# A change to a kernel

A Trainium2 kernel in raw Bass. Each change is traced through the code before it is run; then its result is given, and at the end why.

## The inputs

From the reference program:

~~~python
D_MODEL = 1024
BATCH = 1
SEQ = 1024
DEPTH = 1
DEC_BATCH = 8
DEC_SEQ = 8
PAST_LEN = 8192
PAGE_SIZE = 128
HEAD_DIM = 64
N_RET_HEADS = 8
N_ATT_HEADS = 8
RET_WIDTH = N_RET_HEADS * HEAD_DIM
ATT_WIDTH = N_ATT_HEADS * HEAD_DIM
MIX_WIDTH = RET_WIDTH + ATT_WIDTH
W_IN_COLS = 4 * RET_WIDTH + 3 * ATT_WIDTH
RET_CHUNK = 128
DIL_PATTERNS = ((128, 1), (512, 4), (2048, 16))
MAX_WINDOW = 2048
ATT_BLOCK = 128
N_BUCKETS = 32
MAX_DISTANCE = 2048
ROPE_BASE = 10000.0
D_FF = -(-8 * D_MODEL // (3 * 256)) * 256
NORM_EPS = 1e-6
GN_EPS = 1e-5
kernel_name = 'hymba_retention_dilated_swa_decoder_step'
_drawn_inputs = setup_inputs
def setup_inputs(seed: int = 0) -> dict:
    key = jax.random.key(seed)
    ks = jax.random.split(key, 20)
    f32 = jnp.float32
    L = min(MAX_WINDOW, PAST_LEN)
    nrm = lambda k, shape, s: jax.random.normal(k, shape, f32) * s
    gain = lambda k, shape: 1.0 + 0.05 * jax.random.normal(k, shape, f32)
    return {
        'x_prompt': nrm(ks[0], (BATCH, SEQ, D_MODEL), 1.0),
        'x_sample': nrm(ks[1], (DEC_BATCH, DEC_SEQ, D_MODEL), 1.0),
        'state_ret': nrm(ks[2], (DEPTH, DEC_BATCH, N_RET_HEADS, HEAD_DIM, HEAD_DIM), 1.0),
        'cache_k_win': nrm(ks[3], (DEPTH, DEC_BATCH, L, N_ATT_HEADS, HEAD_DIM), 1.0),
        'cache_v_win': nrm(ks[4], (DEPTH, DEC_BATCH, L, N_ATT_HEADS, HEAD_DIM), 1.0),
        'rel_bias': nrm(ks[5], (N_BUCKETS, N_ATT_HEADS), 0.5),
        'w_in': nrm(ks[6], (DEPTH, D_MODEL, W_IN_COLS), D_MODEL ** -0.5),
        'g_ret': gain(ks[7], (DEPTH, N_RET_HEADS, HEAD_DIM)),
        'w_out': nrm(ks[8], (DEPTH, MIX_WIDTH, D_MODEL), MIX_WIDTH ** -0.5),
        'g_pre_mix': gain(ks[9], (DEPTH, D_MODEL)),
        'g_post_mix': gain(ks[10], (DEPTH, D_MODEL)),
        'g_pre_ffn': gain(ks[11], (DEPTH, D_MODEL)),
        'g_post_ffn': gain(ks[12], (DEPTH, D_MODEL)),
        'w_gu': nrm(ks[13], (DEPTH, D_MODEL, 2 * D_FF), D_MODEL ** -0.5),
        'w_down': nrm(ks[14], (DEPTH, D_FF, D_MODEL), D_FF ** -0.5),
    }
def setup_inputs(seed=0):
    import zlib
    import numpy as np
    out = dict(_drawn_inputs(seed))
    spreads = {}
    factors = {}
    for name, (base, spread) in spreads.items():
        noise = np.random.default_rng([zlib.crc32(name.encode()), seed]).standard_normal(out[name].shape)
        drawn = base * np.exp(spread * noise) if base else spread * noise
        out[name] = __import__('jax').numpy.asarray(drawn.astype(out[name].dtype))
    for name, factor in factors.items():
        out[name] = (out[name] * factor).astype(out[name].dtype)
    return out
~~~

## The kernel

This version passes the check below. Parts that the changes do not touch are left out, as marked.

~~~python
import numpy as np
from contextlib import ExitStack
import concourse.bass as bass
from concourse import mybir
F32 = mybir.dt.float32
F32R = mybir.dt.float32r
ALU = mybir.AluOpType
ACT = mybir.ActivationFunctionType
AXX = mybir.AxisListType.X
D_MODEL, SEQ, DEC_B, DEC_T, PAST = 1024, 1024, 8, 8, 8192
HD, NH, NPAIR = 64, 8, 4
WID = NH * HD
ZC = 7 * WID
L = 2048
# ... lines 15 to 19 left out
TT = PT + 1
# ... lines 21 to 42 left out
def shape_constants():
# ... lines 44 to 48 left out
    pos[PT, 128 - NS:] = PAST + np.arange(NS) % DEC_T
# ... lines 50 to 58 left out
    age[PT, 128 - NS:] = np.arange(NS) % DEC_T + 1
# ... lines 60 to 65 left out
    same = (n[:, None] // DEC_T == n[None, :] // DEC_T)
    c["c_mask_s"] = (same & (n[None, :] >= n[:, None])).astype(np.float32)
    c["c_last_s"] = np.exp(DEC_T * np.repeat(lg[None], NS, 0)).astype(np.float32)
    c["c_chunk_s"] = np.exp(DEC_T * pairs).astype(np.float32)
    c["c_bmask"] = (n[:, None] // DEC_T == np.arange(DEC_B)[None]).astype(np.float32)
# ... lines 71 to 75 left out
    rows += [np.where(p < DEC_T, L + p, 10 * L)]
    rows = np.stack(rows)
    dist = L + np.arange(DEC_T)[None, :, None] - rows[:, None, :]
    by_t = np.zeros((9, N_BUCKETS + 1, STILES * 128), np.float32)
    by_t[:DEC_T] = pattern_rows(dist.transpose(1, 0, 2)).reshape(N_BUCKETS + 1, DEC_T, -1).transpose(1, 0, 2)
    c["c_dist_s"] = by_t.reshape(3, 3 * (N_BUCKETS + 1), -1).transpose(1, 0, 2)
    c["c_whose"] = np.repeat(np.eye(3, dtype=np.float32), N_BUCKETS + 1, 0)
    return {k: np.ascontiguousarray(v) for k, v in c.items()}
def copy_windows(eng, A, kept, row, n):
    flat = lambda name: A[name][0].rearrange("b l h d -> b (l h d)")
# ... lines 86 to 91 stand in the diff
    for _ in range(n):
        pe.matmul(bank, x, w, start=True, stop=True)
def spread(ap, shape):
    return ap.unsqueeze(2).broadcast_to(shape)
TAB_ROWS = 128
ORDER = (2, 0, 1, 3, 4, 5, 6)
ROTATED, GATED, SCALED = (1, 2), 3, 4
# ... lines 99 to 104 left out
        self.A, self.base = A, nc.sbuf_base
# ... lines 106 to 120 left out
def in_projection(nc, A, z, h_hi, h_lo, ident, kept, tab_row, tab, ret):
    GROUPS = ZC // WID
    HK = KT // 2
# ... lines 124 to 126 left out
    at = lambda k, t: TT * k + t
    pooled = lambda k: k in ROTATED or k == GATED
    high_at = lambda t: slice(t * 128, t * 128 + 128) if t < PT else slice(SEQ + NS, SEQ + 2 * NS)
    low_at = lambda t: slice(t * 128, t * 128 + 128) if t < PT else slice(SEQ, SEQ + NS)
    with ExitStack() as ctx:
        sb = lambda n, s, d=F32: ctx.enter_context(nc.sbuf_tensor(n, s, d))
        ps = lambda n, s: ctx.enter_context(nc.psum_tensor(n, s, F32))
        sem = lambda n: nc.alloc_semaphore("p1_" + n)
# ... lines 135 to 155 left out
        turned, hg_ready, hi_ready, lo_ready = map(sem, ("turned", "hg_ready", "hi_ready", "lo_ready"))
        w_hi_ready, w_lo_ready = sem("w_hi_ready"), sem("w_lo_ready")
        z_done, z_evac, part_ready, pool_out = sem("z_done"), sem("z_evac"), sem("part_ready"), sem("pool_out")
# ... lines 159 to 168 left out
        with nc.Block() as block:
# ... lines 170 to 226 left out
            def _(pool):
# ... lines 228 to 234 left out
                def finish(k, t):
                    n, m = at(k, t), at(k - 1, t)
                    pool.wait_ge(z_evac, n + 1)
                    if k in ROTATED:
                        pool.tensor_tensor(part[:, n % 2], part[:, n % 2], turned_part[:, n % 2],
                                           ALU.add).then_inc(part_ready, 1)
# ... lines 241 to 248 left out
                for t in range(TT):
                    n = tile_rows(t)
                    for q in range(2):
                        pool.wait_ge(hi_ready, 2 * t + q + 1)
                        ks = slice(HK * q, HK * q + HK)
                        dst = (h_lo if t < PT else h_hi)[:, ks, low_at(t)]
                        pool.tensor_tensor(dst, hg[:, q, :, 0:n], h_hi[:, ks, high_at(t)].bitcast(F32),
# ... lines 256 to 264 stand in the diff
                    act.wait_ge(x_landed[t % 2], 16 * (t // 2 + 1))
                    act.activation(squares[t % 2][own(t)], xt[t % 2][own(t)], ACT.Square,
                                   accum_out=stat[own(t), 0, t:t + 1]).then_inc(squared, 1)
                def split_weights(k, q):
# ... lines 269 to 272 left out
                def take_low(k):
                    n = at(k, PT)
                    act.wait_ge(z_done, n + 1)
                    if k > 0:
                        act.wait_ge(z_evac, at(k - 1, PT) + 1)
                    act.copy(sums[NS:128, :], z_ps[n % 3][0:NS, :]).then_inc(sample_low, 1)
                def evacuate(k, t):
# ... lines 280 to 288 left out
                    if k == GATED:
                        act.wait_ge(z_evac, n)
                        act.wait_ge(pool_out, at(k - 1, t) - 1)
                        act.activation(part[own(t), n % 2].rearrange("p h d -> p (h d)"), src, ACT.Silu, scale=rstd).then_inc(z_evac, 1)
                    elif k == SCALED:
                        act.wait_ge(share_ready, 1)
                        act.activation(out_slot(act, k, t)[own(t)], src, ACT.Copy, scale=stat[own(t), 3, t:t + 1]).then_inc(z_evac, 1)
                    else:
                        act.activation(out_slot(act, k, t)[own(t)], src, ACT.Copy, scale=rstd).then_inc(z_evac, 1)
# ... lines 298 to 323 left out
            def _(dve):
                def mean(t):
                    dve.wait_ge(squared, t + 1)
                    dve.tensor_scalar(stat[:, 1, t:t + 1], stat[:, 0, t:t + 1], 1.0 / D_MODEL, EPS,
                                      ALU.mult, ALU.add).then_inc(mean_ready, 1)
# ... lines 329 to 454 left out
class DistanceTables:
    K, KEYS = N_BUCKETS + 1, STILES * 128
    rows = staticmethod(lambda g: 66 if g == 2 else 99)
    def __init__(self, nc, ctx, A, tab, bias_p, bias_s):
        sb = lambda n, s, d=F32: ctx.enter_context(nc.sbuf_tensor(n, s, d))
        sem = lambda n: nc.alloc_semaphore("p0_" + n)
        self.A, self.tab, self.bias_p, self.bias_s = A, tab, bias_p, bias_s
# ... lines 462 to 508 left out
def retention(nc, A, z, mix, ident, ret, state_p, tab, bias_p, bias_s, kept_on, stored, sout_ready, ahead):
    with ExitStack() as ctx:
        sb = lambda n, s, d=F32: ctx.enter_context(nc.sbuf_tensor(n, s, d))
        ps = lambda n, s: ctx.enter_context(nc.psum_tensor(n, s, F32))
        sem = lambda n: nc.alloc_semaphore("p2_" + n)
# ... lines 514 to 551 left out
        with nc.Block() as block:
# ... lines 553 to 578 left out
            def _(pool):
# ... lines 580 to 584 left out
                def late(t):
# ... lines 586 to 809 left out
def prompt_attention(nc, A, z, mix_t, bias, ident, q_n, k_n, qk_landed, clear, ahead, second_keys, spare, retained, state_s, S_out, sout_ready):
    UNITS, LAST = NPAIR * PT, NPAIR * PT - 1
# ... lines 812 to 823 left out
    with ExitStack() as ctx:
        sb = lambda n, s, d=F32: ctx.enter_context(nc.sbuf_tensor(n, s, d))
        ps = lambda n, s: ctx.enter_context(nc.psum_tensor(n, s, F32))
        sem = lambda n: nc.alloc_semaphore("p3_" + n)
# ... lines 828 to 1063 left out
def sample_attention(nc, A, z, mix_t, bias_s, ident, K, V_first, q_n, K_landed, V_landed, q_landed, out, w_b):
    RING, GROUPS, EARLY_KEYS = 4, 3, 7
# ... lines 1066 to 1078 left out
    with ExitStack() as ctx:
        sb = lambda n, s, d=F32: ctx.enter_context(nc.sbuf_tensor(n, s, d))
        ps = lambda n, s: ctx.enter_context(nc.psum_tensor(n, s, F32))
        sem = lambda n: nc.alloc_semaphore("p4_" + n)
# ... lines 1083 to 1278 left out
PIECE = 4 * D_MODEL
HELD = KT // 2
class Layout:
# ... lines 1282 to 1285 left out
    LATE = M_SPLIT + 4 * PIECE
# ... lines 1287 to 1289 left out
    BLOCK, SUM = PIECE // 2, 4 * 4 * 384
# ... lines 1291 to 1297 left out
    RAW_D = S4 + 2 * SUM
    T_GU = RAW_D + 2 * PIECE
    STAT = T_GU + 2 * BLOCK
    S2, S3 = LATE, LATE + 2 * SUM
    T_LAST = SMALL + 640
    SPARE = H
# ... lines 1304 to 1323 left out
        at = lambda n, s, o, d=F32: nc.alloc_sbuf_tensor_at(n, s, d, offset=o)
        self.A, self.mix, self.mix_t = A, mix, mix_t
# ... lines 1326 to 1356 left out
class OutProjection:
    def __init__(self, nc, ctx, A, x_mid, h, ident, inputs, w_b):
        at = lambda n, s, o, d=F32: nc.alloc_sbuf_tensor_at(n, s, d, offset=o)
        ps = lambda n, s: ctx.enter_context(nc.psum_tensor(n, s, F32))
        sem = lambda n: nc.alloc_semaphore("p5_" + n)
        self.A, self.x_mid, self.h, self.ident, self.inputs, self.w_b = A, x_mid, h, ident, inputs, w_b
        self.m_hi = at("m_hi", [128, 2, KT, 128], Layout.M_SPLIT, F32R)
        self.m_lo = at("m_lo", [128, 2, KT, 128], Layout.M_SPLIT + 2 * PIECE, F32R)
        late = lambda n, s, i: at(n, s, Layout.LATE + i * PIECE)
# ... lines 1366 to 1381 left out
    HK = KT // 2
# ... lines 1383 to 1584 left out
class Count:
    GROUPS = D_FF // 256
# ... lines 1587 to 1590 left out
    CHAINS = 2 * (GROUPS - 1)
    chain = staticmethod(lambda g, h: 2 * (g - 1) + h)
    first = staticmethod(lambda sub, h, q: 4 * sub + 2 * h + q)
    @classmethod
    def gate_up(cls, g, h, i):
        return cls.FIRST + cls.PER * (g - 1) + (12 + i if h else i if i < 4 else i + 4)
# ... lines 1597 to 1603 left out
    def made(cls, g, h, j):
        return 6 + 26 * (g - 1) + (15 + j if h else j if j < 6 else j + 4) + 1
# ... lines 1606 to 1609 left out
    def stepped(cls, s, pair=3):
        p, g = divmod(s, cls.GROUPS)
        n = 6 + 26 * (cls.GROUPS - 1) + (cls.GROUPS + 3) * p + (4 if s >= cls.SUMMED_AT else 0) + g + 1
        return n + pair if g == cls.GROUPS - 1 else n
    @classmethod
    def ended(cls, pair):
        return cls.stepped(cls.GROUPS * P3 - 1) + pair + 1
    @classmethod
    def used(cls, n):
        if n < cls.FIRST:
            return 3 if n < 4 else 6
        if n < cls.END:
# ... lines 1622 to 1624 left out
            return cls.made(g, 1, cls.CLOSES[r - 12]) if r >= 12 else cls.made(g, 0, cls.CLOSES[r if r < 4 else r - 4])
        m = n - cls.END
        if 2 * cls.SUMMED_AT <= m < 2 * cls.SUMMED_AT + 4:
            return cls.summed(cls.GROUPS - 1, m - 2 * cls.SUMMED_AT)
        return cls.stepped((m if m < 2 * cls.SUMMED_AT else m - 4) // 2)
def out_and_ffn(nc, A, z, x_mid, h, f_d, wt_d, ident, kept, inputs, w_b):
    HK, SUB, GROUPS = KT // 2, 2, Count.GROUPS
# ... lines 1632 to 1640 stand in the diff
        Count.gate_up, Count.down, Count.made, Count.summed, Count.stepped, Count.ended)
    with ExitStack() as ctx:
        at = lambda n, s, o, d=F32: nc.alloc_sbuf_tensor_at(n, s, d, offset=o)
        ps = lambda n, s: ctx.enter_context(nc.psum_tensor(n, s, F32))
        out = OutProjection(nc, ctx, A, x_mid, h, ident, inputs, w_b)
        sem = lambda n: nc.alloc_semaphore("p6_" + n)
# ... lines 1647 to 1652 left out
        raw_d = at("raw_d", [128, SUB, D_MODEL], Layout.RAW_D)
        t2, t3, t4 = (at(n, [128, HK, 128], o) for n, o in (("t2", Layout.T_GU + Layout.BLOCK), ("t3", Layout.T_GU), ("t4", Layout.T_LAST)))
# ... lines 1655 to 1662 left out
        f_sums = [at(f"f_sum{i}", [128, 512], Layout.SPARE + i * Layout.BLOCK) for i in range(4)]
        t_down = [at(f"t_down{i}", [128, 512], o) for i, o in enumerate(
# ... lines 1665 to 1681 left out
        raw_landed, step_landed = [sem(f"raw_landed{i}") for i in range(2)], [sem(f"step_landed{i}") for i in range(4)]
        last_landed, x_landed = [sem(f"last_landed{i}") for i in range(2)], [sem(f"x_landed{i}") for i in range(2)]
        (first_landed, down_landed, g_landed, f_stored, f_sum_stored, t_stored, y_stored) = map(
            sem, ("first_landed", "down_landed", "g_landed", "f_stored", "f_sum_stored", "t_stored", "y_stored"))
        (half_set, s2_formed, s_formed, s3_formed, s_hi_ready, s3_hi_ready, s_ready, s3_ready) = map(
            sem, ("half_set", "s2_formed", "s_formed", "s3_formed", "s_hi_ready", "s3_hi_ready", "s_ready", "s3_ready"))
        (hi_ready, lo_ready, t_ready, done, held_ready, silu_ready, c_ready, f_ready, f_s_hi, f_s_ready, f_sum_ready,
         t_down_ready) = map(sem, ("hi_ready", "lo_ready", "t_ready", "done", "held_ready", "silu_ready", "c_ready", "f_ready",
                                   "f_s_hi", "f_s_ready", "f_sum_ready", "t_down_ready"))
# ... lines 1691 to 1697 left out
        part_of = lambda hh, q, sub: raw[hh][:, HK * q:HK * q + HK, 128 * sub:128 * sub + 128]
        f_cols = {0: ((0, 384, 0),), 1: ((512, 384, 0),), 2: ((384, 128, 0), (896, 192, 128))}
        c_cols = lambda c: slice(CHUNKS[c][0], CHUNKS[c][0] + CHUNKS[c][1])
        early, late = slice(512, 1024), slice(0, 512)
        def gate_up_source(g, hh, i):
            return (part_of(hh, 0, 0), part_of(hh, 1, 0), t2[:, :, :], part_of(hh, 0, 1), t3[:, :, :], part_of(hh, 0, 0),
                    t4[:, :, :], part_of(hh, 1, 1))[i]
# ... lines 1705 to 1722 left out
        with nc.Block() as block:
            @block.sync
            def _(sp):
# ... lines 1726 to 1730 left out
                def load_gate_up(g, hh):
                    if g == 1:
                        sp.wait_ge(lo_ready, Count.FIRST)
                    else:
                        sp.wait_ge(lo_ready, gate_up(g - 1, hh, 7) + 1)
                    c = hh * D_FF + 256 * g
                    sp.dma_start(raw[hh][:, :, :], w_gu[:, :, c:c + 256]).then_inc(raw_landed[hh], 16)
                def load_down(g):
                    if g:
                        sp.wait_ge(t_down_ready, 4 * g)
                        sp.wait_ge(lo_ready, down(g - 1, 3) + 1)
                    sp.dma_start(raw_d[:, :, :], A["w_down"][0, 256 * g:256 * g + 256, :].rearrange("(s p) n -> p s n", p=128)
                                 ).then_inc(down_landed, 16)
                def store_f(g):
                    sp.wait_ge(f_ready, 6 * g + 6)
                    for p, sub, cols in ((P1, 0, late), (P2, 1, late), (P4, 1, early)):
                        sp.dma_start(f_d[p, g], f[:, sub, cols]).then_inc(f_stored, 16)
                def store_f_sums(g):
                    for n, p in enumerate((P5, P6, P3, P7)):
                        sp.wait_ge(f_sum_ready, 4 * g + n + 1)
                        sp.dma_start(f_d[p, g], f_sums[n][:, :]).then_inc(f_sum_stored, 16)
                def store_t(g):
                    for n in range(4):
                        sp.wait_ge(t_down_ready, 4 * g + n + 1)
                        sp.dma_start(wt_d[n, g], t_down[n][:, :]).then_inc(t_stored, 16)
                def load_operands(p, g, dst, landed):
                    if p in (P1, P2, P4):
                        sp.wait_ge(f_stored, 48 * g + 48)
                    else:
                        sp.wait_ge(f_sum_stored, 64 * g + 64)
# ... lines 1761 to 1764 left out
                    else:
                        sp.wait_ge(t_stored, 64 * g + 64)
                        sp.dma_start(dst[:, 1, :], wt_d[{P7: 0, P6: 1, P4: 2, P5: 3}[p], g]).then_inc(landed, 16)
                def load_step(s):
                    if s < 4:
                        sp.wait_ge(lo_ready, gate_up(LAST, s // 2, 7) + 1)
                    else:
                        sp.wait_ge(lo_ready, Count.step(s - 4) + 2)
                    load_operands(s // GROUPS, s % GROUPS, raw_step[s % 4], step_landed[s % 4])
                def load_last(g):
                    if g >= 2:
                        sp.wait_ge(last_lo_ready, 2 * g - 2)
                    else:
                        sp.wait_ge(done, made(LAST, 1, 10))
# ... lines 1779 to 1785 left out
                for hh in range(2):
                    c = hh * D_FF + 128
                    sp.dma_start(raw[hh][:, :, 128:256], w_gu[:, :, c:c + 128]).then_inc(raw_landed[hh], 16)
                out.store_last(sp)
                load_down(0)
# ... lines 1791 to 1796 stand in the diff
                        load_gate_up(g + 1, 0)
# ... lines 1798 to 1817 stand in the diff
                sp.wait_ge(c_ready, 3 * Count.CHAINS)
                sp.dma_start(g_post[:, :], A["g_post_ffn"][0].partition_broadcast(128)).then_inc(g_landed, 16)
                load_x(0)
                load_x(1)
# ... lines 1822 to 1831 left out
                        load_x(i + 2)
                sp.wait_ge(y_stored, 16 * TT)
            @block.gpsimd
            def _(pool):
# ... lines 1836 to 1880 stand in the diff
                    pool.tensor_tensor(s_rest[2][:, :, :], *lo, ALU.subtract).then_inc(s3_formed, 1)
                    pool.wait_ge(s3_formed, 2)
                    pool.tensor_tensor(s_sum[2][:, :, :], s_sum[2][:, :, :], s_rest[2][:, :, :], ALU.add).then_inc(s3_formed, 1)
                def root(i):
# ... lines 1885 to 1891 left out
                pool.wait_ge(out.lo_ready, out.half(PT, 1))
                out.all_stored(pool)
                difference_of_rows()
                for n, (p_out, s_out) in enumerate((("k_prompt", "ks_sample"), ("v_prompt", "vs_sample"))):
                    cols = slice((5 + n) * WID, (6 + n) * WID)
# ... lines 1897 to 1925 stand in the diff
            @block.scalar
            def _(act):
                def split(n):
                    if n >= RING:
                        act.wait_ge(done, Count.used(n - RING))
                    if n < Count.FIRST:
                        if n < 4:
                            act.wait_ge(first_landed, 64)
                        else:
                            act.wait_ge(raw_landed[n // 2 % 2], 16)
                    act.copy(in_slot(slot_hi, n), source(n)).then_inc(hi_ready, 1)
                def split_ahead(n):
                    if n < Count.END:
                        g, r = (n - Count.FIRST) // Count.PER + 1, (n - Count.FIRST) % Count.PER
                        if 4 <= r < 8:
                            act.wait_ge(down_landed, 16 * g)
                        else:
                            hh, i = r // 12, r - 12 if r >= 12 else r if r < 4 else r - 4
                            act.wait_ge(raw_landed[hh], 16 * g + 16)
                            if i in (2, 4, 5, 6):
                                act.wait_ge(t_ready, 4 * Count.chain(g, hh) + {4: 1, 2: 2, 6: 3, 5: 4}[i])
                    else:
                        m = n - Count.END
                        if 2 * Count.SUMMED_AT <= m < 2 * Count.SUMMED_AT + 4:
                            act.wait_ge(down_landed, 16 * GROUPS)
# ... lines 1951 to 1956 left out
                def unit(u):
                    sub, c = divmod(u, 3)
                    n = CHUNKS[c][1]
                    act.wait_ge(done, u + 1)
                    act.activation(silu[:, sub, c_cols(c)], gate_ps[u % 2][:, 0:n], ACT.Silu).then_inc(silu_ready, 1)
                def sample_high(g, sub):
                    act.wait_ge(f_ready, 6 * g + ((3, 6) if g == 0 else (2, 5))[sub])
                    if g:
                        act.wait_ge(done, summed(g - 1, 3))
                    act.copy(f_s[:, sub, 0:NS], f[:, sub, SEQ:NTOK]).then_inc(f_s_hi, 1)
                def hold(g, hh, k):
                    c = Count.chain(g, hh)
                    act.wait_ge(done, made(g, hh, (0, 4, 6)[k]))
# ... lines 1970 to 1972 left out
                def silu_of_sum(g, k, sub, chunk):
                    act.wait_ge(c_ready, 3 * Count.chain(g, 0) + k + 1)
                    cols = silu[:, sub, c_cols(chunk)]
                    act.activation(cols, cols, ACT.Silu).then_inc(silu_ready, 1)
                def silu_of_bank(g, j, product, bank, sub, chunk):
                    act.wait_ge(done, made(g, 0, product))
                    act.wait_ge(f_ready, 6 * g)
                    act.activation(silu[:, sub, c_cols(chunk)], bank[:, 0:CHUNKS[chunk][1]], ACT.Silu).then_inc(silu_ready, 1)
                def copy_pairs(product, first, tiles, cols):
                    for i in range(4):
                        act.wait_ge(done, stepped(GROUPS * product + LAST, i))
                        act.copy(y[tiles[i]][:, cols], pair_a[i]).then_inc(y_copied, 1)
                def split_last(m):
                    g = m // 2
                    act.wait_ge(last_landed[g % 2], 32 * (g // 2) + 32)
                    if m == 0:
                        act.wait_ge(f_sum_stored, 64 * GROUPS)
# ... lines 1990 to 2063 left out
                for s in range(STEPS):
                    if s == Count.SUMMED_AT:
                        for m in range(4):
                            split_ahead(down(LAST, m) + LEAD)
                        act.wait_ge(done, summed(LAST, 3))
                        act.wait_ge(f_stored, 48 * GROUPS)
                        act.wait_ge(f_sum_ready, 4 * GROUPS)
# ... lines 2071 to 2078 left out
                    if s == GROUPS * P1 + LAST:
                        copy_pairs(P1, 0, LATE_TILES, slice(0, 512))
                    if s == GROUPS * P6 + LAST:
                        copy_pairs(P6, 4, LATE_TILES, slice(512, 1024))
                    if s == GROUPS * P7 + LAST:
                        act.wait_ge(t_stored, 64 * GROUPS)
                        copy_pairs(P7, 8, EARLY_TILES, slice(512, 1024))
                    if s == GROUPS * P4 + LAST:
                        copy_pairs(P4, 12, EARLY_TILES, slice(0, 512))
# ... lines 2088 to 2090 left out
            def _(dve):
                def low(n):
                    dve.wait_ge(hi_ready, n + 1)
                    dve.tensor_tensor(in_slot(slot_lo, n), source(n), in_slot(slot_hi, n).bitcast(F32), ALU.subtract).then_inc(lo_ready, 1)
# ... lines 2095 to 2097 left out
                def times(g, j, bank, sub, chunk):
# ... lines 2099 to 2102 left out
                    x.then_inc(f_ready, 1)
                def unit(u):
                    times(0, u, up_ps[u % 2], *divmod(u, 3))
                def sample_low_part(g, sub):
                    dve.wait_ge(f_s_hi, 2 * g + sub + 1)
                    dve.tensor_tensor(f_s[:, sub, NS:128], f[:, sub, SEQ:NTOK], f_s[:, sub, 0:NS].bitcast(F32),
                                      ALU.subtract).then_inc(f_s_ready, 1)
                def add_gate(g, k, product, sub, chunk):
                    dve.wait_ge(done, made(g, 0, product))
                    dve.wait_ge(held_ready, 3 * Count.chain(g, 0) + (1, 3, 2)[k])
                    dve.tensor_tensor(silu[:, sub, c_cols(chunk)], chain_b[:, 0:384], held[:, (0, 2, 1)[k], :], ALU.add).then_inc(c_ready, 1)
                def add_up(g, k, product, j, sub, chunk):
                    to = slice(f_cols[chunk][0][0], f_cols[chunk][0][0] + 384)
                    c = Count.chain(g, 1)
                    dve.wait_ge(done, made(g, 1, product))
                    dve.wait_ge(held_ready, 3 * c + (1, 3, 2)[k])
                    dve.tensor_tensor(f[:, sub, to], chain_b[:, 0:384], held[:, (0, 2, 1)[k], :], ALU.add).then_inc(c_ready, 1)
# ... lines 2120 to 2125 stand in the diff
                        dve.wait_ge(y_copied, copied + i + 1)
                        cols = slice(0, 512) if product == P2 else slice(512, 1024)
                        dve.tensor_tensor(y[tiles[i]][:, cols], y[tiles[i]][:, cols], pair_b[i], ALU.add).then_inc(y_added, 1)
                def low_last(m):
                    dve.wait_ge(last_hi_ready, m + 1)
                    dve.tensor_tensor(last_lo[m][:, :], raw_last[m // 2 % 2][:, m % 2, :], last_hi[m][:, :].bitcast(F32),
                                      ALU.subtract).then_inc(last_lo_ready, 1)
                def finish(i):
# ... lines 2134 to 2136 left out
                    dve.tensor_scalar(stat[rows, 1, t:t + 1], stat[rows, 0, t:t + 1], 1.0 / D_MODEL, EPS,
                                      ALU.mult, ALU.add).then_inc(mean_ready, 1)
# ... lines 2139 to 2143 left out
                    dve.tensor_tensor(y[t][rows, :], y[t][rows, :], x_m[i % 2][rows, :], ALU.add).then_inc(y_ready, 1)
                def sums_of_rows():
                    (a21, a22), (a21_lo, a22_lo) = ((part[0, 1][:, :, :].bitcast(F32), part[1, 1][:, :, :].bitcast(F32)) for part in (h.hi, h.lo))
                    dve.tensor_tensor(s_sum[0][:, :, :], a21, a22, ALU.add).then_inc(s2_formed, 1)
                    dve.tensor_tensor(s_rest[0][:, :, :], a21_lo, a22_lo, ALU.add).then_inc(s2_formed, 1)
                    dve.wait_ge(s2_formed, 2)
                    dve.tensor_tensor(s_sum[0][:, :, :], s_sum[0][:, :, :], s_rest[0][:, :, :], ALU.add).then_inc(s2_formed, 1)
                def less_first_rows():
# ... lines 2152 to 2154 left out
                    dve.tensor_tensor(s_rest[1][:, :, :], s_sum[0][:, :, :], a11, ALU.subtract).then_inc(s2_formed, 1)
                    dve.wait_ge(s2_formed, 4)
                    dve.tensor_tensor(s_sum[1][:, :, :], s_rest[1][:, :, :], a11_lo, ALU.subtract).then_inc(s_formed, 1)
                    dve.wait_ge(s_formed, 1)
                    dve.tensor_tensor(s_rest[3][:, :, :], a12, s_sum[1][:, :, :], ALU.subtract).then_inc(s2_formed, 1)
                    dve.wait_ge(s2_formed, 5)
                    dve.tensor_tensor(s_sum[3][:, :, :], s_rest[3][:, :, :], a12_lo, ALU.add).then_inc(s_formed, 1)
                def low_of_sum(n, i):
                    dve.wait_ge(s_hi_ready, n + 1)
                    dve.tensor_tensor(s_lo[i][:, :, :], s_sum[i][:, :, :], s_hi[i][:, :, :].bitcast(F32), ALU.subtract).then_inc(s_ready, 1)
# ... lines 2165 to 2170 left out
                dve.wait_ge(out.lo_ready, out.half(PT, 1))
                out.all_stored(dve)
                sums_of_rows()
                unit(2)
                less_first_rows()
# ... lines 2176 to 2186 stand in the diff
                sample_low_part(0, 1)
                for g in range(1, GROUPS):
                    for i in range(8):
# ... lines 2190 to 2198 stand in the diff
                            add_gate(g, 2, 10, 1, 0)
                    for i in range(8):
                        low_ahead(gate_up(g, 1, i) + LEAD)
                        if i == 1:
                            dve.wait_ge(f_stored, 48 * g)
                            dve.wait_ge(f_sum_ready, 4 * g)
# ... lines 2205 to 2210 stand in the diff
                        if i == 6:
                            dve.wait_ge(done, made(g, 1, 8))
                            times(g, 3, chain_a, 0, 1)
                        if i == 7:
                            dve.wait_ge(done, made(g, 1, 9))
# ... lines 2216 to 2221 stand in the diff
                            low_ahead(down(LAST, m) + LEAD)
                        for c in range(2):
                            cols = slice(512 * c, 512 * c + 512)
                            dve.wait_ge(sample_low, c + 1)
                            dve.tensor_tensor(y[PT][0:NS, cols], sample_ps[c][0:NS, :], y[PT][0:NS, cols], ALU.add).then_inc(folded, 1)
# ... lines 2227 to 2234 left out
                    if s == GROUPS * P2 + LAST:
                        add_pairs(P2, 0, LATE_TILES, 0)
                    if s == GROUPS * P5 + LAST:
# ... lines 2238 to 2240 left out
                for i in range(4):
                    t = LATE_TILES[i]
                    dve.wait_ge(done, ended(i))
                    dve.wait_ge(y_copied, 4 + i + 1)
                    dve.tensor_tensor(y[t][:, early], y[t][:, early], pair_b[i], ALU.add).then_inc(y_added, 1)
# ... lines 2246 to 2249 left out
            def _(pe):
                def first_unit(u):
                    sub, c = divmod(u, 3)
                    n = CHUNKS[c][1]
                    if u >= 2:
                        pe.wait_ge(f_ready, u - 1)
# ... lines 2256 to 2267 left out
                    mm.then_inc(done, 1)
                def product(n, bank, x, fresh):
# ... lines 2270 to 2276 left out
                    mm.then_inc(done, 1)
                def sample_products(g):
                    pe.wait_ge(f_s_ready, 2 * g + 2)
                    for m in range(4):
                        sub, c = divmod(m, 2)
                        n = down(g, m)
                        pe.wait_ge(lo_ready, n + 1)
# ... lines 2284 to 2287 left out
                def chain(g, hh):
                    c = Count.chain(g, hh)
                    n = [gate_up(g, hh, i) for i in range(8)]
                    pe.wait_ge(lo_ready, n[0] + 1)
                    if hh:
                        pe.wait_ge(silu_ready, 6 * g + 4)
                    else:
                        pe.wait_ge(f_ready, 6 * g if g == 1 else 6 * g - 2)
                    product(n[0], chain_a, moving[P1], True)
                    product(n[0], rest_ps[0], first_rows[0, 2], True)
                    pe.wait_ge(lo_ready, n[1] + 1)
                    if c:
                        pe.wait_ge(c_ready, 3 * c)
                    product(n[1], chain_b, moving[P2], True)
                    product(n[1], rest_ps[0], first_rows[1, 2], False)
                    pe.wait_ge(lo_ready, n[2] + 1)
                    pe.wait_ge(held_ready, 3 * c + 1)
                    if c == 0:
                        pe.wait_ge(s_ready, 1)
                    product(n[2], chain_a, moving[P6], False)
                    pe.wait_ge(lo_ready, n[3] + 1)
                    if hh:
                        pe.wait_ge(silu_ready, 6 * g + 5)
                    else:
                        pe.wait_ge(f_ready, 6 * g if g == 1 else 6 * g - 1)
                    product(n[3], rest_ps[1], first_rows[0, 2], True)
                    if not hh:
                        sample_products(g - 1)
                    pe.wait_ge(lo_ready, n[4] + 1)
                    pe.wait_ge(held_ready, 3 * c + 2)
                    if c == 0:
                        pe.wait_ge(s3_ready, 1)
                    product(n[4], chain_a, moving[P7], False)
                    pe.wait_ge(lo_ready, n[5] + 1)
                    pe.wait_ge(c_ready, 3 * c + 1)
                    if c == 0:
                        pe.wait_ge(s_ready, 3)
                    product(n[5], chain_b, moving[P5], True)
                    pe.wait_ge(lo_ready, n[6] + 1)
                    pe.wait_ge(held_ready, 3 * c + 3)
                    product(n[6], chain_a, moving[P4], False)
                    pe.wait_ge(lo_ready, n[7] + 1)
                    product(n[7], rest_ps[1], first_rows[1, 2], False)
                    pe.wait_ge(c_ready, 3 * c + 2)
                    product(n[7], chain_b, moving[P3], False)
# ... lines 2333 to 2392 left out
def hymba_layer(nc, A):
# ... lines 2394 to 2400 left out
    kept = nc.alloc_semaphore("kept")
# ... lines 2402 to 2454 left out
    A = {n: nc.dram_tensor(n, a.shape, mybir.dt.from_np(a.dtype), kind="ExternalInput").ap() for n, a in arrays.items()}
    for n, shape in OUTPUTS.items():
        A[n] = nc.dram_tensor(n, shape, F32, kind="ExternalOutput").ap()
# ... lines 2458 to 2460 left out
~~~

## The check

Each version is built for the chip and then run in the instruction-level simulator with its race detector on. The run must end, and the outputs must be finite and agree with the reference within bounds. A version can fail by a data race, a semaphore race, a deadlock, NaN or inf, wrong values, a read of memory that it has not written, or a refusal by the build. The simulator fills memory that was never written with NaN and refuses most reads of bytes that still belong to an earlier tile.

## Change 1, to the kernel above

~~~diff
--- before.py
+++ after.py
@@ -86,6 +86,7 @@
     for new, old in (("ks_sample", "cache_k_win"), ("vs_sample", "cache_v_win")):
         eng.dma_start(flat(new)[:, bass.ds(row * WID, n * WID)],
                       flat(old)[:, bass.ds(row * WID + DEC_T * WID, n * WID)]).then_inc(kept, 16)
+SHARE, COPIED_FIRST = (L - DEC_T) // 60, 24
 def tile_rows(t):
     return 128 if t < PT else NS
 def keep_awake(pe, bank, x, w, n):
@@ -256,9 +257,18 @@
                                            ALU.subtract).then_inc(lo_ready, 1)
                     rstd(t)
                 pool.wait_ge(ret.tab_landed, ret.TABS)
+                def copies(k, t):
+                    n = at(k, t) - TT
+                    if n % 2 and n < 2 * COPIED_FIRST:
+                        copy_windows(pool, A, kept, n // 2 * SHARE, SHARE)
                 for k in (*ROTATED, GATED):
                     for t in range(TT):
                         finish(k, t)
+                        copies(k, t)
+                for k in range(GATED + 1, GROUPS):
+                    for t in range(TT):
+                        pool.wait_ge(z_evac, at(k, t) + 1)
+                        copies(k, t)
             @block.scalar
             def _(act):
                 def square(t):
@@ -1632,9 +1642,9 @@
     LAST, RING, LEAD = GROUPS - 1, Count.RING, 6
     LATE_PAIRS = 2
     STEPS = GROUPS * P3
+    PACED = [(24 + 8 * n // 5, 24 + 8 * (n + 1) // 5) for n in range(Count.CHAINS)]
     EARLY_TILES, LATE_TILES = (3, 4, 5, 7), (0, 1, 2, 6)
     FINAL = (PT, 3, 4, 0, 5, 1, 7, 2, 6)
-    SHARE = (L - DEC_T) // 60
     w_gu = A["w_gu"][0].rearrange("(k p) n -> p k n", p=128)
     at_rows = lambda t: slice(0, tile_rows(t))
     gate_up, down, made, summed, stepped, ended = (
@@ -1791,6 +1801,7 @@
                 load_gate_up(1, 0)
                 load_gate_up(1, 1)
                 out.all_stored(sp)
+                store_t(0)
                 for g in range(1, GROUPS):
                     store_f(g - 1)
                     if g < LAST:
@@ -1798,20 +1809,19 @@
                     else:
                         load_step(0)
                         load_step(1)
+                    load_down(g)
                     store_f_sums(g - 1)
-                    store_t(g - 1)
-                    load_down(g)
                     if g < LAST:
                         load_gate_up(g + 1, 1)
                     else:
                         load_step(2)
                         load_step(3)
+                    store_t(g)
                 store_f(LAST)
                 load_step(4)
                 load_step(5)
                 store_f_sums(LAST)
                 load_step(6)
-                store_t(LAST)
                 load_step(7)
                 sp.wait_ge(f_stored, 48 * GROUPS)
                 sp.wait_ge(f_sum_ready, 4 * GROUPS)
@@ -1836,45 +1846,6 @@
                 def copies(n, m):
                     for i in range(n, m):
                         copy_windows(pool, A, kept, i * SHARE, SHARE)
-                def third(g, hh):
-                    c = Count.chain(g, hh)
-                    pool.wait_ge(raw_landed[hh], 16 * g + 16)
-                    if c:
-                        pool.wait_ge(lo_ready, gate_up(*((g, 0) if hh else (g - 1, 1)), 4) + 1)
-                    pool.tensor_tensor(t3[:, :, :], part_of(hh, 1, 1), part_of(hh, 0, 1), ALU.subtract).then_inc(t_ready, 1)
-                    pool.wait_ge(t_ready, 4 * c + 1)
-                    pool.tensor_tensor(t2[:, :, :], t3[:, :, :], part_of(hh, 0, 0), ALU.add).then_inc(t_ready, 1)
-                def fourth(g, hh):
-                    c = Count.chain(g, hh)
-                    pool.wait_ge(t_ready, 4 * c + 2)
-                    if c:
-                        pool.wait_ge(lo_ready, gate_up(*((g, 0) if hh else (g - 1, 1)), 6) + 1)
-                    pool.tensor_tensor(t4[:, :, :], part_of(hh, 1, 0), t2[:, :, :], ALU.subtract).then_inc(t_ready, 1)
-                    pool.wait_ge(lo_ready, gate_up(g, hh, 0) + 1)
-                    pool.tensor_tensor(part_of(hh, 0, 0), part_of(hh, 0, 1), part_of(hh, 0, 0), ALU.subtract).then_inc(t_ready, 1)
-                def sums_of_f(g):
-                    pool.wait_ge(f_ready, 6 * g + 6)
-                    if g:
-                        pool.wait_ge(f_sum_stored, 64 * g)
-                    else:
-                        pool.wait_ge(s_ready, 3)
-                    pool.tensor_tensor(f_sums[0][:, :], f[:, 0, early], f[:, 1, early], ALU.add).then_inc(f_sum_ready, 1)
-                    pool.wait_ge(f_sum_ready, 4 * g + 1)
-                    pool.tensor_tensor(f_sums[1][:, :], f_sums[0][:, :], f[:, 0, late], ALU.subtract).then_inc(f_sum_ready, 1)
-                    pool.wait_ge(f_sum_ready, 4 * g + 2)
-                    pool.tensor_tensor(f_sums[2][:, :], f[:, 1, late], f_sums[1][:, :], ALU.subtract).then_inc(f_sum_ready, 1)
-                    pool.tensor_tensor(f_sums[3][:, :], f[:, 0, late], f[:, 0, early], ALU.subtract).then_inc(f_sum_ready, 1)
-                def differences_of_down(g):
-                    pool.wait_ge(down_landed, 16 * g + 16)
-                    if g:
-                        pool.wait_ge(t_stored, 64 * g)
-                    left, right = slice(0, 512), slice(512, 1024)
-                    pool.tensor_tensor(t_down[0][:, :], raw_d[:, 1, right], raw_d[:, 0, right], ALU.subtract).then_inc(t_down_ready, 1)
-                    pool.wait_ge(t_down_ready, 4 * g + 1)
-                    pool.tensor_tensor(t_down[1][:, :], t_down[0][:, :], raw_d[:, 0, left], ALU.add).then_inc(t_down_ready, 1)
-                    pool.wait_ge(t_down_ready, 4 * g + 2)
-                    pool.tensor_tensor(t_down[2][:, :], raw_d[:, 1, left], t_down[1][:, :], ALU.subtract).then_inc(t_down_ready, 1)
-                    pool.tensor_tensor(t_down[3][:, :], raw_d[:, 0, right], raw_d[:, 0, left], ALU.subtract).then_inc(t_down_ready, 1)
                 def difference_of_rows():
                     hi, lo = ((part[0, 0][:, :, :].bitcast(F32), part[0, 1][:, :, :].bitcast(F32)) for part in (h.hi, h.lo))
                     pool.tensor_tensor(s_sum[2][:, :, :], *hi, ALU.subtract).then_inc(s3_formed, 1)
@@ -1897,29 +1868,17 @@
                     pool.dma_start(A[p_out][0, 0].rearrange("s h d -> s (h d)"), z[0:SEQ, cols]).then_inc(kept, 16)
                     pool.dma_start(A[s_out][0, :, L - DEC_T:L].rearrange("b t h d -> b t (h d)"),
                                    z[SEQ:NTOK, cols].rearrange("(b t) c -> b t c", b=DEC_B)).then_inc(kept, 16)
-                third(1, 0)
                 pool.wait_ge(s3_hi_ready, 1)
                 pool.tensor_tensor(s_lo[2][:, :, :], s_sum[2][:, :, :], s_hi[2][:, :, :].bitcast(F32), ALU.subtract).then_inc(s3_ready, 1)
-                fourth(1, 0)
                 for g in range(1, GROUPS):
-                    copies(4 * g - 4, 4 * g - 2)
-                    third(g, 1)
-                    sums_of_f(g - 1)
-                    fourth(g, 1)
-                    copies(4 * g - 2, 4 * g)
-                    differences_of_down(g - 1)
-                    if g < LAST:
-                        third(g + 1, 0)
-                        fourth(g + 1, 0)
-                sums_of_f(LAST)
-                differences_of_down(LAST)
+                    for hh in range(2):
+                        pool.wait_ge(done, made(g, hh, 1))
+                        copies(*PACED[2 * g - 2 + hh])
                 pool.wait_ge(half_set, 2)
                 root(0)
-                for p in range(5):
-                    pool.wait_ge(done, stepped(GROUPS * p))
-                    copies(40 + 4 * p, 42 + 4 * p)
+                for p in range(4):
                     pool.wait_ge(done, stepped(GROUPS * p + 5))
-                    copies(42 + 4 * p, 44 + 4 * p)
+                    copies(56 + p, 57 + p)
                 for i in range(1, TT):
                     root(i)
                 pool.wait_ge(kept, 16 * (4 + 2 * 60))
@@ -2120,6 +2079,46 @@
                     dve.wait_ge(c_ready, 3 * c + k + 1)
                     dve.wait_ge(silu_ready, 6 * g + j + 1)
                     dve.tensor_tensor(f[:, sub, to], f[:, sub, to], silu[:, sub, c_cols(chunk)], ALU.mult).then_inc(f_ready, 1)
+                def third(g, hh):
+                    c = Count.chain(g, hh)
+                    dve.wait_ge(raw_landed[hh], 16 * g + 16)
+                    if c:
+                        dve.wait_ge(lo_ready, gate_up(*((g, 0) if hh else (g - 1, 1)), 4) + 1)
+                    dve.tensor_tensor(t3[:, :, :], part_of(hh, 1, 1), part_of(hh, 0, 1), ALU.subtract).then_inc(t_ready, 1)
+                    dve.wait_ge(t_ready, 4 * c + 1)
+                    dve.tensor_tensor(t2[:, :, :], t3[:, :, :], part_of(hh, 0, 0), ALU.add).then_inc(t_ready, 1)
+                def fourth(g, hh):
+                    c = Count.chain(g, hh)
+                    dve.wait_ge(t_ready, 4 * c + 2)
+                    if c:
+                        dve.wait_ge(lo_ready, gate_up(*((g, 0) if hh else (g - 1, 1)), 6) + 1)
+                    dve.tensor_tensor(t4[:, :, :], part_of(hh, 1, 0), t2[:, :, :], ALU.subtract).then_inc(t_ready, 1)
+                    dve.wait_ge(lo_ready, gate_up(g, hh, 0) + 1)
+                    dve.tensor_tensor(part_of(hh, 0, 0), part_of(hh, 0, 1), part_of(hh, 0, 0), ALU.subtract).then_inc(t_ready, 1)
+                def sums_of_f(g):
+                    dve.wait_ge(f_ready, 6 * g + 6)
+                    if g:
+                        dve.wait_ge(f_sum_stored, 64 * g)
+                    else:
+                        dve.wait_ge(s_ready, 3)
+                        dve.wait_ge(s3_formed, 3)
+                    dve.tensor_tensor(f_sums[0][:, :], f[:, 0, early], f[:, 1, early], ALU.add).then_inc(f_sum_ready, 1)
+                    dve.wait_ge(f_sum_ready, 4 * g + 1)
+                    dve.tensor_tensor(f_sums[1][:, :], f_sums[0][:, :], f[:, 0, late], ALU.subtract).then_inc(f_sum_ready, 1)
+                    dve.wait_ge(f_sum_ready, 4 * g + 2)
+                    dve.tensor_tensor(f_sums[2][:, :], f[:, 1, late], f_sums[1][:, :], ALU.subtract).then_inc(f_sum_ready, 1)
+                    dve.tensor_tensor(f_sums[3][:, :], f[:, 0, late], f[:, 0, early], ALU.subtract).then_inc(f_sum_ready, 1)
+                def differences_of_down(g):
+                    dve.wait_ge(down_landed, 16 * g + 16)
+                    if g:
+                        dve.wait_ge(t_stored, 64 * g)
+                    left, right = slice(0, 512), slice(512, 1024)
+                    dve.tensor_tensor(t_down[0][:, :], raw_d[:, 1, right], raw_d[:, 0, right], ALU.subtract).then_inc(t_down_ready, 1)
+                    dve.wait_ge(t_down_ready, 4 * g + 1)
+                    dve.tensor_tensor(t_down[1][:, :], t_down[0][:, :], raw_d[:, 0, left], ALU.add).then_inc(t_down_ready, 1)
+                    dve.wait_ge(t_down_ready, 4 * g + 2)
+                    dve.tensor_tensor(t_down[2][:, :], raw_d[:, 1, left], t_down[1][:, :], ALU.subtract).then_inc(t_down_ready, 1)
+                    dve.tensor_tensor(t_down[3][:, :], raw_d[:, 0, right], raw_d[:, 0, left], ALU.subtract).then_inc(t_down_ready, 1)
                 def add_pairs(product, first, tiles, copied):
                     for i in range(4):
                         dve.wait_ge(done, stepped(GROUPS * product + LAST, i))
@@ -2176,11 +2175,14 @@
                 sample_low_part(0, 0)
                 low_of_sum(0, 1)
                 unit(3)
+                third(1, 0)
                 for n in range(8, 12):
                     low(n)
+                fourth(1, 0)
                 low_of_sum(1, 0)
                 unit(4)
                 low_of_sum(2, 3)
+                differences_of_down(0)
                 unit(5)
                 low(12)
                 low(13)
@@ -2190,9 +2192,14 @@
                         low_ahead(gate_up(g, 0, i) + LEAD)
                         if i == 1:
                             add_gate(g, 0, 2, 0, 0)
+                        if i == 2:
+                            third(g, 1)
                         if i == 3:
                             for m in range(4):
                                 low_ahead(down(g - 1, m) + LEAD)
+                            fourth(g, 1)
+                        if i == 4:
+                            sums_of_f(g - 1)
                         if i == 5:
                             add_gate(g, 1, 7, 1, 1)
                         if i == 7:
@@ -2205,6 +2212,12 @@
                             add_up(g, 0, 2, 0, 0, 0)
                             dve.wait_ge(done, made(g, 1, 3))
                             times(g, 1, rest_ps[0], 0, 2)
+                        if i == 2 and g < LAST:
+                            third(g + 1, 0)
+                        if i == 3 and g < LAST:
+                            fourth(g + 1, 0)
+                        if i == 6:
+                            differences_of_down(g)
                         if i == 5:
                             sample_low_part(g, 0)
                             add_up(g, 1, 7, 2, 1, 1)
@@ -2216,6 +2229,7 @@
                             times(g, 4, rest_ps[1], 1, 2)
                             add_up(g, 2, 10, 5, 1, 0)
                     sample_low_part(g, 1)
+                sums_of_f(LAST)
                 for s in range(STEPS):
                     if s == Count.SUMMED_AT:
                         for m in range(4):
~~~

### Trace

1. Hunks in order.
   - `SHARE, COPIED_FIRST` become module names.
   - The in-projection Pool gains `copies(k, t)`, issuing window DMAs on `kept`, plus waits on `z_evac`.
   - `PACED` replaces the local `SHARE`.
   - SP: `store_t(0)` goes before the loop, `load_down(g)` before `store_f_sums`, and `store_t(g)` to the end of each trip.
   - Pool loses `third`, `fourth`, `sums_of_f` and `differences_of_down`; its copies are paced by `done`.
   - DVE gains those four functions and their calls (`t2`, `t3`, `t4`, `raw`, `f_sums`, `t_down`; `t_ready`, `f_sum_ready`, `t_down_ready`), with one new wait, `s3_formed` at 3.

2. Constants. D_FF is 2816, so GROUPS = 11, LAST = 10 and CHAINS = 20. `first` gives indices 0..7, so FIRST = 8. The index layout gives PER = 20 and END = 208. With b = 8 + 20(g-1): `gate_up(g,0,0..3)` = b..b+3, `down(g-1,m)` = b+4..b+7, `gate_up(g,0,4..7)` = b+8..b+11, `gate_up(g,1,i)` = b+12+i. LEAD = 6.

3. Are all window rows copied once? TT = 9, so n runs 0..53, and odd n below 48 gives shares 0..23. `PACED` runs from 24 to 24 + 160//5 = 56, contiguously. The last loop gives 56..59. That is 60 shares of 34 rows, 2040 rows in all. Each share adds 32 to `kept`, plus four other DMAs, matching `16 * (4 + 2 * 60)`. The destinations are disjoint from one another and from the last 8 rows, which `z` fills.

4. Can Pool's `z_evac` waits hang? The largest is at(6,8)+1 = 63, one past the last index, in the numbering ACT uses when evacuating. ACT's visible need of Pool concerns `pool_out` from `finish`, and the added DMAs wait for nothing else. It closes.

5. First trip on DVE. `third(1,0)` waits for `raw_landed[0]` at 32: 16 from the half load and 16 from `load_gate_up(1,0)`, which needs `lo_ready` 8. `low(8)` needs the same load. `third` raises `t_ready` to 2 before `low(10)`, whose ACT split takes `t2`. `fourth(1,0)` waits for `lo_ready` 9, which `low(8)` has given; `c` is 0, so its other `lo_ready` wait is absent.
   Could ACT stand at split 10 (`t_ready` 2) while DVE stands at `unit(3)` for a silu? That needs ACT to split 10 before `unit(3)`. The ACT order is left out, so this cannot be decided.

6. Middle trip, first half. At i = 2 `low_ahead(b+8)` has run, so `lo_ready` reaches b+9, exactly what `third(g,1)` waits for: gate_up(g,0,4)+1. At i = 3 the lows b+9 and b+10..b+13 run before `fourth(g,1)`, which wants b+11 and b+13. ACT first wants `t2` of this chain for b+14, whose low comes at i = 4, after `third`. For b+16, b+17 and b+18 the products `t3`, the changed part and `t4` already exist. No self-wait is ahead of its producer.

7. Middle trip, second half. At i = 2 `low_ahead(b+20)` precedes `third(g+1,0)`, which wants b+17. At i = 3 `fourth(g+1,0)` wants b+19 and b+21, both behind it. `low_ahead(b+22)`, which reads `t2`, is at i = 4.
   Overwrites: `t3` is rewritten after the low of index 4, and `low` itself waits for `hi_ready`, covering ACT's read. `t4` is rewritten after index 6. The part is rewritten after index 0 and after `t_ready` 4c+2, which covers the read for `t2`. A raw reload waits for index 7, later than every derived source. Reads after writes on DVE are gated by `t_ready`, as the Trainium skill requires even on one Vector engine.

8. SP against DVE. `store_t(0)` needs `t_down_ready` 4, from `differences_of_down(0)`. That needs `down_landed` 16, and `load_down(0)` precedes it on SP. In trip g, SP issues `store_f(g-1)`, the raw[0] load, `load_down(g)`, `store_f_sums(g-1)` and the raw[1] load before blocking in `store_t(g)`. DVE reaches `differences_of_down(g)` at second i = 6; up to there it needs `f_stored` 48g, raw[0] and `down_landed` 16g+16, all from that list, and from earlier `t_stored` 64g, by the previous trip's `store_t`, `raw_landed[1]` 16g+16 and `f_sum_stored` 64(g-1).
   Is `load_down(g)` safe? It waits for `t_down_ready` 4g and the low of down(g-1,3), so the readers of `raw_d` have finished.

9. Does `sums_of_f` meet its inputs? At trip g it waits for `f_ready` 6g, met by the previous group, and `f_sum_stored` 64(g-1), issued in SP trip g-1. The writes to `f` start at i = 1 of the second half, behind `f_sum_ready` 4g and `f_stored` 48g.
   For g = 0, `f_sums` lies at `SPARE = H`, where Pool also reads h in `difference_of_rows`. Pool's own wait on `s3_formed` at 2 used to cover that. The new `s3_formed` at 3 covers both Pool subtractions, and `s_ready` 3 the DVE side.

10. Last trip. At g = 10, i = 2, index b+20 = 208 is step 0; `load_step(0)` waits for gate_up(10,0,7)+1, already behind. Step 2 is wanted at i = 6; `load_step(2)` waits for 208, met at i = 1, and stands before `store_t(10)`. `sums_of_f(LAST)` wants `f_ready` 66 and `f_sum_stored` 640, both reachable. `load_step(4)`, (5) and (6) want 210, 212 and 214; lows through 213 ran by i = 7. No cycle appears.

11. Removed Pool waits. `differences_of_down(0)` formerly followed `f_ready` 6, `s_ready` 3 and `lo_ready` 21 on Pool, and Pool's `s_lo[2]` subtraction. It now follows `unit(4)` and `low_of_sum(2, 3)`. Would `t_down` overwrite bytes still read by the last first unit or by Pool's third sum? Its offsets are left out, so no overlap can be shown.

12. Semaphores and operands. `t_ready`, `f_sum_ready` and `t_down_ready` each had Pool as their visible producer and now have DVE. The operands are the same SBUF tensors with whole-partition starts, legal on DVE. Pool's `done` targets are raised by PE, which has no visible wait on Pool's copies.

13. Weighing. The visible counts all close, several by exactly one. The riskiest new access is the first write of `f_sums` into H from another engine, closed by `dve.wait_ge(s3_formed, 3)`. The residual doubt is the early write of `t_down` (a race, if its bytes overlap) and the unseen ACT order before `unit(3)` (a deadlock). The forecast is that the version passes.

Verdict before the run: it passes the check (chance of passing: 72 in 100).

### Result

The version passed the check. It also gave the right result on a Trainium2 chip.

## Why change 1 passed

A near version deadlocked:

~~~text
DeadlockException: Deadlock detected!
simulate(): machine quiescent with 13 timeline(s) still parked — deadlock:
  Core 0: DVE waits for an instruction of its own.
  The program has branches, so an instruction said to be still to come may never run.
  Core 0: DVE is stuck at I-9448 (TensorTensor, kernel.py:2095): p6_lo_ready (Sem216) is 18 and must be >= 19. DVE I-9452 (TensorTensor, kernel.py:2053) would add 1, but comes 2 instructions after this wait, on the same engine; 325 more instructions would add to it.
[cut]
~~~

From that version to this one:

~~~diff
--- before.py
+++ after.py
@@ -2196,7 +2196,7 @@
                             third(g, 1)
                         if i == 3:
-                            fourth(g, 1)
                             for m in range(4):
                                 low_ahead(down(g - 1, m) + LEAD)
+                            fourth(g, 1)
                         if i == 4:
                             sums_of_f(g - 1)
~~~

The easiest place to break is `fourth(g, 1)`, now on DVE, because DVE itself raises `lo_ready` through `low`. It waits for `gate_up(g, 0, 6) + 1`, then for `gate_up(g, 1, 0) + 1`. For g = 1 these are 19 and 21.

At i = 3, `low_ahead(gate_up(g, 0, i) + LEAD)` covers index 17, leaving `lo_ready` at 18. The loop `low_ahead(down(g - 1, m) + LEAD)` then covers 18 to 21, bringing it to 22. Standing after that loop, `fourth(g, 1)` finds both waits met.

The near version calls it before the loop. Its message gives exactly these numbers: `p6_lo_ready` "is 18 and must be >= 19" at I-9448, and I-9452, which would add 1, comes two instructions later on the same engine. The two TensorTensors of `fourth` stand between the wait and that increment; I-9452 is likely `low(18)`.

The rule is from the code and the message: an engine that runs its instructions in order cannot pass a wait whose missing increment it issues later. The Trainium skill's account of VectorE as strict FIFO agrees. In the starting kernel the same waits stood on Pool, so DVE's lows could advance past them. This version also ran right on the chip; the near version there is not run.

The trace in hindsight. The forecast was right. Step 6 decided it: it placed the lows of b+10 to b+13 before `fourth(g,1)` and found its wants, b+11 and b+13. For g = 1, b = 8, that is 19 and 21 against 22, and the near run's 18 and 19 agree. Steps 5 and 7 test the other `fourth` calls the same way.



Steps 5, 11 and 12 rested partly on left-out lines. The result shows no deadlock from ACT's order before `unit(3)`, and no race found by the checker from the early write of `t_down`; the offsets themselves stay unprinted.

To carry over. When work moves onto the engine that raises the semaphore it waits on, count that engine's own increments issued before the call, and place the call only after the one that meets its largest wait.
